# A change to a kernel

A Trainium2 kernel in Tile for eight cores. Each change is traced through the code before it is run; then its result is given, and at the end why.

## The inputs

From the reference program:

~~~python
D_MODEL = 1024
BATCH = 1
SEQ = 256
DEPTH = 1
CHUNK = 64
N_META = 16
EPS = 1e-6
DN_HEADS = 8
DN_HEAD_DIM = 128
DN_QK = DN_HEADS * DN_HEAD_DIM
DN_V = DN_HEADS * DN_HEAD_DIM
CONV_WIDTH = 4
GLA_HEADS = 4
GLA_KEY_DIM = 128
GLA_VAL_DIM = 256
GLA_QK = GLA_HEADS * GLA_KEY_DIM
GLA_V = GLA_HEADS * GLA_VAL_DIM
GLA_RANK = 16
GLA_TAU = 16.0
N_GROUPS = 8
EXPERTS_PER_GROUP = 8
N_EXPERTS = N_GROUPS * EXPERTS_PER_GROUP
TOP_K = 2
D_EXPERT = 512
MOE_BLOCK = 256
IN_SPLITS = (DN_QK, DN_QK, DN_V, DN_V, DN_HEADS, DN_HEADS,
             GLA_QK, GLA_QK, GLA_V, GLA_V, GLA_RANK, D_MODEL, D_MODEL)
D_IN = sum(IN_SPLITS)
kernel_name = 'streaming_hybrid_deltanet_gla_hmoe'
_drawn_inputs = setup_float32
def setup_float32(seed: int = 0) -> dict:
    key = jax.random.key(0)
    ks = jax.random.split(key, 24)
    def nrm(k, shape, scale):
        return jax.random.normal(k, shape, jnp.float32) * scale
    def gain(k, shape):
        return 1.0 + 0.05 * jax.random.normal(k, shape, jnp.float32)
    dt = jnp.exp(jax.random.uniform(ks[5], (DEPTH, DN_HEADS), jnp.float32,
                                    minval=float(np.log(1e-3)), maxval=float(np.log(1e-1))))
    return {
        'x': nrm(ks[0], (BATCH, SEQ, D_MODEL), 1.0),
        'meta_tokens': nrm(ks[1], (N_META, D_MODEL), 1.0),
        'norm_mix': gain(ks[2], (DEPTH, D_MODEL)),
        'w_in': nrm(ks[3], (DEPTH, D_MODEL, D_IN), D_MODEL ** -0.5),
        'conv_dn': nrm(ks[4], (DEPTH, CONV_WIDTH, DN_QK * 2 + DN_V), CONV_WIDTH ** -0.5),
        'a_log': jnp.log(jax.random.uniform(ks[6], (DEPTH, DN_HEADS), jnp.float32, minval=1.0, maxval=16.0)),
        'dt_bias': dt + jnp.log(-jnp.expm1(-dt)),
        'norm_head_dn': gain(ks[7], (DEPTH, DN_HEAD_DIM)),
        'w_proj_dn': nrm(ks[8], (DEPTH, DN_V, D_MODEL), DN_V ** -0.5),
        'w_alpha': nrm(ks[9], (DEPTH, GLA_RANK, GLA_QK), GLA_RANK ** -0.5),
        'b_alpha': nrm(ks[10], (DEPTH, GLA_QK), 0.1),
        'norm_head_gla': gain(ks[11], (DEPTH, GLA_VAL_DIM)),
        'w_proj_gla': nrm(ks[12], (DEPTH, GLA_V, D_MODEL), GLA_V ** -0.5),
        'w_out': nrm(ks[13], (DEPTH, D_MODEL, D_MODEL), D_MODEL ** -0.5),
        'norm_ffn': gain(ks[14], (DEPTH, D_MODEL)),
        'w_group': nrm(ks[15], (DEPTH, D_MODEL, N_GROUPS), D_MODEL ** -0.5),
        'b_group': nrm(ks[16], (DEPTH, N_GROUPS), 0.01),
        'w_router': nrm(ks[17], (DEPTH, D_MODEL, N_EXPERTS), D_MODEL ** -0.5),
        'b_router': nrm(ks[18], (DEPTH, N_EXPERTS), 0.01),
        'w1': nrm(ks[19], (DEPTH, N_EXPERTS, D_MODEL, D_EXPERT), D_MODEL ** -0.5),
        'w3': nrm(ks[20], (DEPTH, N_EXPERTS, D_MODEL, D_EXPERT), D_MODEL ** -0.5),
        'w2': nrm(ks[21], (DEPTH, N_EXPERTS, D_EXPERT, D_MODEL), D_EXPERT ** -0.5),
        'norm_final': gain(ks[22], (D_MODEL,)),
    }
def setup_float32(seed=0):
    import zlib
    import numpy as np
    out = dict(_drawn_inputs(seed))
    spreads = {}
    factors = {'b_group': 5.026, 'b_router': 13.187, 'norm_head_gla': 2.69}
    for name, (base, spread) in spreads.items():
        noise = np.random.default_rng([zlib.crc32(name.encode()), seed]).standard_normal(out[name].shape)
        drawn = base * np.exp(spread * noise) if base else spread * noise
        out[name] = __import__('jax').numpy.asarray(drawn.astype(out[name].dtype))
    for name, factor in factors.items():
        out[name] = (out[name] * factor).astype(out[name].dtype)
    return out
def setup_inputs():
    return {k: jnp.asarray(v).astype(jnp.bfloat16) for k, v in setup_float32(0).items()}
~~~

## The kernel

This version passes the check below. Parts that the changes do not touch are left out, as marked.

~~~python
import numpy as np
from concourse import bass, mybir
F32 = mybir.dt.float32
BF = mybir.dt.bfloat16
HF = mybir.dt.float16
U32 = mybir.dt.uint32
I32 = mybir.dt.int32
AF = mybir.ActivationFunctionType
OP = mybir.AluOpType
AX = mybir.AxisListType
ALLC = ("core_a", "core_b", "hbm")
D = 1024
EPS = 1e-6
CAP = 64
GROUPS = [list(range(8))]
DUMP = None
# ... lines 17 to 33 left out
class Arena:
    def __init__(self, pool, size):
        self.pool, self.holes, self.held = pool, [(0, size)], {}
    def tile(self, shape, dt, name, top=False):
        n = mybir.dt.size(dt)
        for d in shape[1:]:
            n *= d
        n = -(-n // 32) * 32
        holes = list(enumerate(self.holes))
        for i, (o, sz) in holes[::-1] if top else holes:
            if sz >= n:
                if top:
                    self.holes[i:i + 1] = [(o, sz - n)] if sz > n else []
                    o = o + sz - n
                else:
                    self.holes[i:i + 1] = [(o + n, sz - n)] if sz > n else []
                t = self.pool.tile(shape, dt, name=name, offset=o)
                assert name not in self.held, name
                self.held[name] = (o, n)
                return t
        raise ValueError("arena full: %s %d %s" % (name, n, self.holes))
    def free(self, *names):
        for nm in names:
            self.holes.append(self.held.pop(nm))
        self.holes.sort()
        merged = []
        for o, n in self.holes:
            if merged and merged[-1][0] + merged[-1][1] == o:
                merged[-1] = (merged[-1][0], merged[-1][1] + n)
            else:
                merged.append((o, n))
        self.holes = merged
# ... lines 66 to 80 left out
def kernel(tc, ins, outs):
# ... lines 82 to 84 left out
    V, S, G, T = nc.vector, nc.scalar, nc.gpsimd, nc.tensor
    out = outs[0]
    sq = nc.sync
# ... lines 88 to 90 left out
    es = contextlib.ExitStack()
    with es:
        cp = es.enter_context(tc.tile_pool(name="const", bufs=1))
        ps = es.enter_context(tc.tile_pool(name="ps", bufs=7, space=bass.MemoryType.PSUM))
        psy = es.enter_context(tc.tile_pool(name="psy", bufs=1, space=bass.MemoryType.PSUM))
        mp = Arena(es.enter_context(tc.tile_pool(name="arena", bufs=1)), ARENA_BYTES)
        def bank(dt=F32):
            return ps.tile([128, 512 if dt == F32 else 1024], dt, tag="b", name="bk")
        def nosync(inst, *after):
            for a in after:
                tc.add_manual_dep(inst.ins, a.ins.name, mybir.DependencyInfo(mybir.DependencyClass.NoSync, mybir.DependencyReason.DATA), reason="issue order")
            return inst
# ... lines 103 to 107 left out
        S.dma_start(out=x_m[:], in_=ins["meta_tokens"][:, :])
        rwa = cp.tile([20, 128], BF, name="rwa")
        S.dma_start(out=rwa[0:8, :], in_=ins["norm_mix"][0, :].rearrange("(k p) -> k p", p=128))
# ... lines 111 to 114 left out
        G.dma_start(out=cb[:].rearrange("p a b -> p (a b)"), in_=ctab[:, :])
        Cb = {n: cb[:, k, :] for k, n in enumerate(cnames)}
        pid = nc.sync.partition_id()
        gpid = nc.gpsimd.partition_id()
# ... lines 119 to 121 left out
        def paced(dma, depth):
            if len(flight) >= depth:
                tc.add_manual_dep(dma.ins, flight[-depth].ins.name, mybir.DependencyInfo(mybir.DependencyClass.Sync, mybir.DependencyReason.DATA), reason="pacing")
            flight.append(dma)
        def late(inst):
            return tc.keep_in_program_order(inst)
        def wload(name, off, n):
            w = mp.tile([128, 8, n], BF, name="w_" + name)
            paced(sq.dma_start(out=w[:], in_=ins["w_in"][0, :, bass.ds(off, n)].rearrange("(k p) c -> p k c", p=128)), 3)
# ... lines 131 to 142 left out
        w_pd = mp.tile([128, 8, 128], BF, name="w_pd")
        paced(sq.dma_start(out=w_pd[:], in_=ins["w_proj_dn"][0].rearrange("(k p) c -> p k c", p=128)), 3)
        w_pg = mp.tile([128, 8, 128], BF, name="w_pg")
        paced(sq.dma_start(out=w_pg[:], in_=ins["w_proj_gla"][0].rearrange("(k p) c -> p k c", p=128)), 3)
        w_o = mp.tile([128, 8, 128], BF, name="w_o")
        paced(sq.dma_start(out=w_o[:], in_=ins["w_out"][0].rearrange("(k p) c -> p k c", p=128)), 3)
        x_s = mp.tile([128, 2, 128], BF, name="x_s")
        V.tensor_copy(x_s[:], x_t[:, :, bass.ds(vpid * 128, 128)])
        w_ab = mp.tile([128, 8, 2], BF, name="w_ab")
        w_al = cp.tile([16, 128], BF, name="w_al")
        rwb = cp.tile([12, 128], BF, name="rwb")
        ald = cp.tile([128, 2], BF, name="ald")
# ... lines 155 to 162 stand in the diff
            for s in range(3):
                G.dma_start(out=rwa[8 + 4 * s:12 + 4 * s, :], in_=ins["conv_dn"][0, :, bass.ds(s * 1024 + gpid * 128, 128)])
            G.dma_start(out=w_ab[:, :, 0:1], in_=ins["w_in"][0, :, bass.ds(4096 + gpid, 1)].rearrange("(k p) c -> p k c", p=128))
            G.dma_start(out=w_ab[:, :, 1:2], in_=ins["w_in"][0, :, bass.ds(4104 + gpid, 1)].rearrange("(k p) c -> p k c", p=128))
            G.dma_start(out=ald[:, 0:1], in_=ins["a_log"][:, :].partition_broadcast(128).rearrange("p a b -> p (a b)"))
            G.dma_start(out=ald[:, 1:2], in_=ins["dt_bias"][:, :].partition_broadcast(128).rearrange("p a b -> p (a b)"))
            G.dma_start(out=w_lr[:], in_=ins["w_in"][0, :, 7184:7200].rearrange("(k p) c -> p k c", p=128))
            G.dma_start(out=w_al[:], in_=ins["w_alpha"][0])
            G.dma_start(out=rwb[0:8, :], in_=ins["norm_ffn"][0, :].rearrange("(k p) -> k p", p=128))
            G.dma_start(out=rwb[8:9, :], in_=ins["norm_head_dn"][0:1, :])
            G.dma_start(out=rwb[9:10, :], in_=ins["norm_head_gla"][0:1, :])
            G.dma_start(out=rwb[10:11, :], in_=ins["b_alpha"][0:1, :])
            G.dma_start(out=rwb[11:12, :], in_=ins["norm_ffn"][0:1, bass.ds(gpid * 128, 128)])
            G.dma_start(out=w_r[:, 0:8], in_=ins["w_group"][0])
# ... lines 177 to 183 stand in the diff
        we = {}
        def stream(limit=24, reserve=0, after=None):
            while todo and len(we) < limit and mp.room(8192 + reserve):
                nm, e = todo.pop(0)
                w = mp.tile([128, 8, 512] if nm != "w2" else [128, 4, D], BF, name="%s_%d" % (nm, e), top=True)
                src = ins[nm][0, e].rearrange("(k p) f -> p k f", p=128)
                if (nm, e) == ("w2", 7):
                    dma = sq.dma_start(out=w[:, 0:2], in_=src[:, 0:2])
                    nosync(dma, flight[-1])
                    paced(dma, 2)
                    dma = sq.dma_start(out=w[:, 2:4], in_=src[:, 2:4])
                else:
                    dma = sq.dma_start(out=w[:], in_=src)
# ... lines 197 to 199 left out
                if flight:
                    nosync(dma, flight[-1])
                paced(dma, 2)
                we[nm, e] = w
        stream(10)
        epsc = cp.tile([128, 1], F32, name="epsc")
        V.memset(epsc[:], EPS)
        onesb = cp.tile([128, 128], BF, name="onesb")
        V.memset(onesb[:], 1.0)
        onesf = cp.tile([128, 128], F32, name="onesf")
        V.memset(onesf[:], 1.0)
        idb = Cb["id"]
        idh = cp.tile([128, 128], HF, name="idh")
        V.tensor_copy(idh[:], idb)
        C = {}
        for n in ("id", "ui", "pair"):
            C[n] = cp.tile([128, 128], F32, name="f_" + n)
            V.tensor_copy(C[n][:], Cb[n])
            C[n] = C[n][:]
        lm = cp.tile([128, 7, 128], BF, name="lm")
        usb = cp.tile([128, 128], BF, name="usb")
        V.tensor_scalar(usb[:], Cb["lev"], 0.0, None, OP.is_ge)
        seg = cp.tile([128, L], F32, name="seg")
# ... lines 223 to 227 left out
        iof = cp.tile([128, 64], F32, name="iof")
        G.iota(iof[:], [[1, 64]], base=0, channel_multiplier=0, allow_small_or_imprecise_dtypes=True)
        slot = cp.tile([128, 8], F32, name="slot")
# ... lines 231 to 233 left out
        def exp_(o, i, **kw):
            return S.activation(o, i, AF.Exp, **kw)
# ... lines 236 to 241 left out
        def rsqrt_(o, i, scale, n=128):
            S.activation(o, i, AF.Ln, scale=scale, bias=epsc[:n, :])
            return exp_(o, o, scale=-0.5)
        XT = [x_m[:, :], x_t[:, 0, :], x_t[:, 1, :]]
        junk = cp.tile([128, D], BF, name="junk")
# ... lines 247 to 270 left out
        ENG = mybir.EngineType
        ms = tc.manual_schedule(engines={ENG.PE, ENG.Activation, ENG.DVE, ENG.Pool})
# ... lines 273 to 281 left out
        for nm in "kqv":
# ... lines 283 to 436 left out
        colb = cp.tile([128, 12], F32, name="colb")
        V.tensor_copy(colb[:], tp[:, 0:12])
        DC = {}
        def level_a(lv):
            st_ = {"lv": lv, "ts": [t for t in (1, 2, 0) if 1 << lv < NN[t]], "nd": {}, "p": {}}
            for t in st_["ts"]:
                n = NN[t]
                st_["nd"][t] = mp.tile([n, 2, n], HF, name="D%d_%d" % (t, lv))
                st_["p"][t] = bank(HF if lv == 0 else F32)
                if lv == 0:
                    T.transpose(st_["p"][t][0:n, 0:n], ams[t, 0], idh[0:n, 0:n])
# ... lines 448 to 450 left out
        def level_b(st_):
            lv = st_["lv"]
            st_["Q"] = {}
            for t in st_["ts"]:
                n = NN[t]
                if lv == 0:
                    V.tensor_tensor(st_["nd"][t][0:n, 1, :], idb[0:n, 0:n], ams[t, 0], OP.subtract)
                else:
                    q = mp.tile([n, n], HF, name="Q%d_%d" % (t, lv))
                    S.copy(q[0:n, 0:n], st_["p"][t][0:n, 0:n])
                    st_["Q"][t] = q
        def level_c(st_):
            lv = st_["lv"]
            for t in st_["ts"]:
                n = NN[t]
                nd = st_["nd"][t]
                if lv == 0:
                    V.tensor_tensor(nd[0:n, 0, :], idb[0:n, 0:n], st_["p"][t][0:n, 0:n], OP.subtract)
                else:
                    dc, q = DC[t], st_["Q"][t]
                    p1 = bank()
                    T.matmul(p1[0:n, 0:n], dc[0:n, 1, :], q[0:n, 0:n], start=True, stop=True)
                    if 2 << lv >= n:
                        V.tensor_tensor(nd[0:n, 0, :], dc[0:n, 0, :], p1[0:n, 0:n], OP.subtract)
                    else:
# ... lines 476 to 481 stand in the diff
        pgq = projT(W["gq"], lo=16)
        level_c(lv)
        qnT = ft("qnT", L, HF)
# ... lines 485 to 490 stand in the diff
        zst[0][0]()
        lv = level_a(1)
        S.activation(lab[:], pla[:, 0:L], AF.Abs, bias=colb[:, 10:11])
        level_b(lv)
        V.tensor_scalar(la[:], pla[:, 0:L], colb[:, 10:11], None, OP.add)
        pgk = projT(W["gk"])
        exp_(lab[:], lab[:], scale=-1.0)
        level_c(lv)
        ln1p_(lab[:], lab[:])
# ... lines 500 to 507 left out
        V.scalar_tensor_tensor(la[:], la[:], 0.0, lab[:], OP.min, OP.subtract)
# ... lines 509 to 512 left out
        V.tensor_tensor_scan(bb[:], seg[:], la[:], 0.0, OP.mult, OP.add)
# ... lines 514 to 523 left out
        G.tensor_tensor(dm[:], b4, b4[:, :, 31:32].to_broadcast([128, 4, 64]), OP.subtract)
        dl = ft("dl")
        V.tensor_scalar(dl[:, 0:16], bb[:, 0:16], bb[:, 15:16], None, OP.subtract)
        V.tensor_tensor(dl[:, 16:L].rearrange("p (c j) -> p c j", j=64), b4, b4[:, :, 63:64].to_broadcast([128, 4, 64]), OP.subtract)
# ... lines 528 to 570 left out
        def dn_ops(t, e):
            n = NN[t]
            if e is S:
                S.activation(kb_tok[t][0:n, :], tpn[t][0:n, 0:128], AF.Copy, scale=bec[0:n, t:t + 1])
                S.activation(kd_tok[t][0:n, :], tpn[t][0:n, 0:128], AF.Copy, scale=eld[0:n, t:t + 1])
                S.activation(vb[t][0:n, :], tpn[t][0:n, 128:256], AF.Copy, scale=beta[0:n, t:t + 1])
# ... lines 577 to 587 left out
        T.transpose(tp[0:16, 0:128], kdT[:, 0:16], idh[:])
        T.transpose(tp[:, 128:256], kdT[:, 16:144], idh[:])
        T.transpose(tp[:, 256:384], kdT[:, 144:272], idh[:])
# ... lines 591 to 600 left out
        exp_(Eb[:], gcb[:])
        S.copy(gv[:, 1, :], pgv[1][:, 0:256])
        for t in (1, 2):
            pqk[t] = bank()
            T.matmul(pqk[t][:, 0:128], knT[:, OFF[t]:OFF[t] + 128], qnT[:, OFF[t]:OFF[t] + 128], start=True, stop=True)
        level_c(lv)
        Dtb = {t: DC[t][0:NN[t], 0, :] for t in range(3)}
        dn_ops(2, V)
        for t in (1, 2):
            dT[t] = ft("dT%d" % t, 128)
            V.tensor_scalar(dT[t][:], gcb[:, OFF[t]:OFF[t] + 128], gcc[:, t:t + 1], 0.0, OP.subtract, OP.min)
            exp_(dT[t][:], dT[t][:])
# ... lines 613 to 618 stand in the diff
        for c in range(4):
            sf[c], sb[c] = ft("sf%d" % c, 256), ft("sfb%d" % c, 256, BF)
        nwT = {}
        pw = {}
        for t in (1, 2):
            pw[t] = bank()
            T.matmul(pw[t][:, 0:128], kb_tok[t][:], Dtb[t], start=True, stop=True)
        pv0 = bank()
        T.matmul(pv0[0:16, 0:128], Dtb[0], vb[0][0:16, :], start=True, stop=True)
        ps0 = bank()
        T.matmul(ps0[:, 0:256], kd_m[:], gvm[:], start=True, stop=True)
        for t in (1, 2):
            nwT[t] = ft("nwT%d" % t, 128, HF)
            S.activation(nwT[t][:], pw[t][:, 0:128], AF.Copy, scale=-1.0)
# ... lines 633 to 639 left out
        Sn0, Snb0, Snb1 = ft("Sn0", 128), ft("Snb0", 128, BF), ft("Snb1", 128, BF)
# ... lines 641 to 656 left out
        V.scalar_tensor_tensor(Snb1[:], Sn0[:], Eb[:, e:e + 1], pS1[:, 0:128], OP.mult, OP.add)
# ... lines 658 to 690 left out
        pat = {}
        for t in range(2):
            pat[t] = bank()
            T.matmul(pat[t][:, 0:128], ke[:, t * 128:(t + 1) * 128], qe[:, t * 128:(t + 1) * 128], start=True, stop=True)
        at = {}
        for t in range(2):
            at[t] = ft("at%d" % t, 128, HF)
            V.tensor_tensor(at[t][:], pat[t][:, 0:128], Cb["gm"], OP.mult)
# ... lines 699 to 705 left out
        oT = mp.tile([128, 2, 256], HF, name="oT")
# ... lines 707 to 709 left out
        for t, do in ((0, do1), (1, do2)):
            od = ft("od%d" % t, 128, HF)
            V.scalar_tensor_tensor(od[:], do[:], dn_s[t + 1][:, 1:2], szr[:, t, 0, :], OP.mult, OP.mult)
            T.transpose(tpo[:, t * 128:(t + 1) * 128], od[:], idh[:])
        for t in range(2):
            og = ft("og%d" % t, 128, HF)
            V.scalar_tensor_tensor(og[:], pog[t][:, bass.ds(own, 128)], g_s[t][:, 1:2], szr[:, t, 1, :], OP.mult, OP.mult)
            T.transpose(tpg[:, t * 128:(t + 1) * 128], og[:], idh[:])
        S.activation(oT[:, 0, :], tpo[:, 0:256], AF.Copy, scale=colb[:, 8:9])
        o_last = V.tensor_scalar(oT[:, 1, :], tpg[:, 0:256], colb[:, 9:10], None, OP.mult)
        if DUMP:
            DUMP("oT", oT[:])
        sig = {}
        pgt_ = {}
        for nm in ("gd", "gg"):
            pgt_[nm] = projT(W[nm], lo=16)
            sig[nm] = ft("sig" + nm, 256)
        for a_, b_ in zip(sig_steps(sig["gd"][:], pgt_["gd"][:, 0:256]), sig_steps(sig["gg"][:], pgt_["gg"][:, 0:256])):
# ... lines 728 to 734 stand in the diff
        for t in range(2):
            T.transpose(tp[:, t * 128:(t + 1) * 128], x_s[:, t, :], idb[:])
# ... lines 737 to 747 stand in the diff
            if gate is not None:
                prev = T.matmul(pw_[:, 0:8], onesb[:], gate, start=True, stop=True)
            for _ in range(n):
                m = T.matmul(pw_[:], onesb[:], lm[:, 0:4, :], start=True, stop=True)
# ... lines 752 to 759 stand in the diff
        pg = bank()
        for k in range(8):
            T.matmul(pd[:, 0:256], w_pd[:, k, :], G1[:, k, 0:256], start=(k == 0), stop=(k == 7))
        for k in range(8):
            T.matmul(pg[:, 0:256], w_pg[:, k, :], G1[:, k, 256:512], start=(k == 0), stop=(k == 7))
        m1 = mp.tile([128, 256], F32, name="m1")
        V.tensor_tensor(m1[:], pd[:, 0:256], sig["gd"][:], OP.mult)
        m2 = mp.tile([128, 256], F32, name="m2")
        V.tensor_tensor(m2[:], pg[:, 0:256], sig["gg"][:], OP.mult)
        mg = mp.tile([128, 256], HF, name="mg")
# ... lines 770 to 782 stand in the diff
        V.tensor_tensor(hsT[:], p[:, 0:256], xsT[:], OP.add)
        p = bank()
# ... lines 785 to 940 stand in the diff
                for nm in ("w1", "w3", "w2"):
# ... lines 942 to 1034 stand in the diff
~~~

## The check

Each version is built for the chip and then run in the instruction-level simulator with its race detector on. The run must end, and the outputs must be finite and agree with the reference within bounds. A version can fail by a data race, a semaphore race, a deadlock, NaN or inf, wrong values, a read of memory that it has not written, or a refusal by the build. The simulator fills memory that was never written with NaN and refuses most reads of bytes that still belong to an earlier tile. Tile gives a tile its slot at its first write; tiles of one tag take their slots in the order in which the code first writes them, while other ready work may be reordered; a deadlock over slots is found when the kernel is built. The race detector takes semaphore waits and drains, with what follows from them, as order. Queue order serves between TensorE's matmuls and transposes, except in the row-tile case below; on another engine it does not order a compute instruction's write after an earlier compute instruction's read, whatever the distance. It also counts as data races, when nothing orders them, two engines on one PSUM bank and 32-partition quadrant, reads included; two matmuls from different row tiles of one tiling mode into one bank and quadrant; and two Pool instructions in which different Q7 cores both read or both write the same 16 partitions, the cores being counted from each operand's start partition. A wait on an engine's compute instruction covers its earlier compute instructions. Most reads of SBUF or PSUM bytes last written under another tensor's name are refused, padding included.

## Change 1, to the kernel above

~~~diff
--- before.py
+++ after.py
@@ -155,8 +155,8 @@
         w_r = cp.tile([128, 72], BF, name="w_r")
         b_r = cp.tile([128, 72], BF, name="b_r")
         g_fin = cp.tile([128, 512], BF, name="g_fin")
-        pidoh = cp.tile([128, 8], F32, name="pidoh")
-        eye8 = nc.inline_tensor(np.eye(8, dtype=np.float32), name="eye8")
+        pidc = cp.tile([128, 1], F32, name="pidc")
+        ranks = nc.inline_tensor(np.arange(8, dtype=np.float32)[:, None], name="ranks")
         w_lr = mp.tile([128, 8, 16], BF, name="w_lr")
         W["lr"] = w_lr
         with nc.allow_non_contiguous_dma(reason="small vectors"):
@@ -177,7 +177,7 @@
             G.dma_start(out=w_r[:, 8:72], in_=ins["w_router"][0])
             G.dma_start(out=b_r[:, 0:8], in_=ins["b_group"][0, :].partition_broadcast(128))
             G.dma_start(out=b_r[:, 8:72], in_=ins["b_router"][0, :].partition_broadcast(128))
-            G.dma_start(out=pidoh[:], in_=eye8[bass.ds(gpid, 1), :].rearrange("a b -> (a b)").partition_broadcast(128))
+            G.dma_start(out=pidc[:], in_=ranks[bass.ds(gpid, 1), :].rearrange("a b -> (a b)").partition_broadcast(128))
             G.dma_start(out=g_fin[0:64, :], in_=ins["norm_final"][0:512].partition_broadcast(64))
             G.dma_start(out=g_fin[64:128, :], in_=ins["norm_final"][512:1024].partition_broadcast(64))
         todo = [(nm, e) for e in range(8) for nm in ("w1", "w3", "w2")]
@@ -476,6 +476,17 @@
                         T.matmul(p1[0:n, n:2 * n], q[0:n, 0:n], dc[0:n, 1, :], start=True, stop=True)
                         V.tensor_tensor(nd[0:n], dc[0:n], p1[0:n, 0:2 * n].rearrange("p (a b) -> p a b", a=2), OP.subtract)
             DC.update(st_["nd"])
+        class Gather:
+            def __init__(self, *dst):
+                self.dst = dst
+                self.es = contextlib.ExitStack()
+                self.cc = self.es.enter_context(tc.collective(replica_groups=GROUPS, shared_outs=list(dst), sems=len(dst)))
+            def send(self, *srcs):
+                pat = srcs[-1]
+                incs = [self.cc.remote_dma_broadcast_einops(d, s_, remote_sem=r, repeat=pat) for d, s_, r in zip(self.dst, srcs, self.cc.sems)]
+                for d, r, inc in zip(self.dst, self.cc.sems, incs):
+                    self.cc.wait_inc(r, inc, acquire=[d])
+                self.es.close()
         lv = level_a(0)
         level_b(lv)
         zevac(1)
@@ -485,6 +496,7 @@
         V.scalar_tensor_tensor(qnT[:], sil["q"][:], 128.0 ** -0.5, ri["q"][:], OP.mult, OP.mult)
         conv("v")
         mp.free(*[a + b for a in ("xc", "y", "sg", "sil", "sqq", "ri", "w_") for b in "kq"], "w_v", "x_t", "x_m", "xn", "gb0", "gb1", "gb2", "de0", "de1", "de2")
+        G1 = mp.tile([128, 8, 512], HF, name="G1")
         pla = bank()
         T.matmul(pla[:, 0:L], w_al[:], lrT[:], start=True, stop=True)
         la, lab, bb = ft("la"), ft("lab"), ft("bb")
@@ -613,6 +625,7 @@
             G.tensor_tensor(dT[t][:], dT[t][:], Cb["ui"], OP.mult)
         qdT = ft("qdT", L, HF)
         G.tensor_tensor(qdT[:], qnT[:], Eb[:], OP.mult)
+        ag1 = Gather(G1[:])
         exp_(eq[:], dmf, scale=1.0 / 16)
         exp_(ek[:], dmf, scale=-1.0 / 16)
         sb, sf = {}, {}
@@ -728,7 +741,7 @@
             a_()
             b_()
         ms.__exit__(None, None, None)
-        keep = ("oT", "siggd", "siggg", "w_pd", "w_pg", "w_o", "x_s")
+        keep = ("oT", "G1", "siggd", "siggg", "w_pd", "w_pg", "w_o", "x_s")
         mp.free(*[n for n in mp.held if n not in keep and n[:3] not in ("w1_", "w2_", "w3_")])
         tp = bank(BF)
         xsT = mp.tile([128, 256], F32, name="xsT")
@@ -737,11 +750,6 @@
         V.tensor_copy(xsT[:], tp[:, 0:256])
         gw = cp.tile([128, 72], F32, name="gw")
         V.tensor_scalar(gw[:], w_r[:], colb[:, 11:12], None, OP.mult)
-        def allgather(dst, src, pat):
-            with tc.collective(replica_groups=GROUPS, shared_outs=[dst], sems=1) as cc:
-                (recv,) = cc.sems
-                inc = cc.remote_dma_broadcast_einops(dst, src, remote_sem=recv, repeat=pat)
-                cc.wait_inc(recv, inc, acquire=[dst])
         def keep_warm(n, gate=None):
             pw_ = bank()
             prev = None
@@ -752,8 +760,7 @@
                 if prev is not None:
                     nosync(m, prev)
                 prev = m
-        G1 = mp.tile([128, 8, 512], HF, name="G1")
-        allgather(G1[:], oT[:].rearrange("p a b -> p (a b)"), "R p f -> S p R f")
+        ag1.send(oT[:].rearrange("p a b -> p (a b)"), "R p f -> S p R f")
         stream(len(we) + 2, after=o_last)
         keep_warm(10)
         pd = bank()
@@ -770,13 +777,14 @@
         mg_i = V.tensor_tensor(mg[:], m1[:], m2[:], OP.add)
         mp.free("G1", "oT", "siggd", "siggg", "m1", "m2", "w_pd", "w_pg")
         G2 = mp.tile([128, 8, 256], HF, name="G2")
-        allgather(G2[:], mg[:], "R p f -> S p R f")
+        Gather(G2[:]).send(mg[:], "R p f -> S p R f")
         stream(len(we) + 1, after=mg_i)
-        pay = mp.tile([128, 274], F32, name="pay")
-        payh = pay[:, 0:128].bitcast(HF)
-        hs = mp.tile([128, 2, 128], F32, name="hs")
+        pay = mp.tile([128, 202], F32, name="pay")
+        payh = pay[:, 0:200].bitcast(HF)
         hsT = mp.tile([128, 256], F32, name="hsT")
         keep_warm(7)
+        ms = tc.manual_schedule(engines={ENG.PE, ENG.Activation, ENG.DVE})
+        ms.__enter__()
         p = bank()
         for k in range(8):
             T.matmul(p[:, 0:256], w_o[:, k, :], G2[:, k, :], start=(k == 0), stop=(k == 7))
@@ -785,156 +793,137 @@
         for t in range(2):
             for k in range(8):
                 T.matmul(p[:, t * 128:(t + 1) * 128], G2[:, k, t * 128:(t + 1) * 128], w_o[:, k, :], start=(k == 0), stop=(k == 7))
-        lg = pay[:, 128:274].rearrange("p (t c) -> p t c", t=2)
         prt = bank()
         for t in range(2):
             T.matmul(prt[:, t * 72:(t + 1) * 72], hsT[:, t * 128:(t + 1) * 128], gw[:], start=True, stop=True)
-        V.tensor_tensor(hs[:].rearrange("p t c -> p (t c)"), p[:, 0:256], x_s[:].rearrange("p t c -> p (t c)"), OP.add)
-        V.tensor_copy(lg[:, :, 0:72], prt[:, 0:144].rearrange("p (t c) -> p t c", t=2))
-        for t in range(2):
-            S.activation(junk[:, 0:128], hs[:, t, :], AF.Square, accum_out=lg[:, t, 72:73])
-        pay_i = V.tensor_copy(payh, hs[:].rearrange("p t c -> p (t c)"))
-        mp.free("G2", "w_o", "x_s", "hs", "hsT", "xsT")
-        G3 = mp.tile([128, 8, 274], F32, name="G3")
+        V.tensor_tensor(payh[:, 0:256], p[:, 0:256], x_s[:].rearrange("p t c -> p (t c)"), OP.add)
+        for t in range(2):
+            S.activation(junk[:, 0:128], payh[:, t * 128:(t + 1) * 128], AF.Square, accum_out=pay[:, 200 + t:201 + t])
+        pay_i = V.tensor_copy(payh[:, 256:400], prt[:, 0:144])
+        mp.free("G2", "w_o", "x_s", "hsT", "xsT")
+        G3 = mp.tile([128, 8, 202], F32, name="G3")
         keep_warm(6)
-        allgather(G3[:], pay[:], "R p f -> S p R f")
+        Gather(G3[:]).send(pay[:], "R p f -> S p R f")
         stream(24, 50000, after=pay_i)
         h2 = G3[:, :, 0:128].bitcast(HF).rearrange("p r (t c) -> p r t c", t=2)
-        Lg = mp.tile([128, 146], F32, name="Lg")
-        V.tensor_reduce(Lg[:], G3[:, :, 128:274].rearrange("p r c -> p c r"), AX.X, OP.add)
-        Lg3 = Lg[:].rearrange("p (t c) -> p t c", t=2)
-        if DUMP:
-            DUMP("Lg", Lg[:])
-        rs = mp.tile([128, 2], F32, name="rs")
-        rsqrt_(rs[:], Lg3[:, :, 72], 1.0 / D)
-        lo = mp.tile([128, 2, 72], F32, name="lo")
-        hn = mp.tile([128, 8, 2, 128], HF, name="hn")
-        mx = mp.tile([128, 2, 8], F32, name="mx")
-        mi = mp.tile([128, 2, 8], U32, name="mi")
-        jk8 = mp.tile([128, 8], F32, name="jk8")
-        gsum = mp.tile([128, 2], F32, name="gsum")
-        nm_ = mp.tile([128, 2], F32, name="nm_")
-        gi = mp.tile([128, 2], F32, name="gi")
-        oh = mp.tile([128, 2, 8], F32, name="oh")
-        for t in range(2):
-            V.scalar_tensor_tensor(lo[:, t, :], Lg3[:, t, 0:72], rs[:, t:t + 1], b_r[:], OP.mult, OP.add)
-            S.activation(hn[:, :, t, :], h2[:, :, t, :], AF.Copy, scale=rs[:, t:t + 1])
+        def st2(name, shape=(), dt=F32):
+            return mp.tile([128, 2] + list(shape), dt, name=name)
+        def per8(a):
+            return a.unsqueeze(2).to_broadcast([128, 2, 8])
+        def iof8(n=8):
+            return iof[:, 0:n].unsqueeze(1).to_broadcast([128, 2, n])
+        plg = bank()
+        for r in range(8):
+            T.matmul(plg[:, 0:144], idh[:], G3[:, r, 128:200].bitcast(HF), start=(r == 0), stop=(r == 7))
+        plg3 = plg[:, 0:144].rearrange("p (t c) -> p t c", t=2)
+        ssr, rs = st2("ssr"), st2("rs")
+        V.tensor_reduce(ssr[:], G3[:, :, 200:202].rearrange("p r t -> p t r"), AX.X, OP.add)
+        rsqrt_(rs[:], ssr[:], 1.0 / D)
+        lo = st2("lo", [72])
+        mx, mi = st2("mx", [8]), st2("mi", [8], U32)
+        gi, oh, nm_, mine, mr = st2("gi"), st2("oh", [8], BF), st2("nm_"), st2("mine"), st2("mr")
+        for t in range(2):
+            V.scalar_tensor_tensor(lo[:, t, 0:8], plg3[:, t, 0:8], rs[:, t:t + 1], b_r[:, 0:8], OP.mult, OP.add)
+        for t in range(2):
             V.max(mx[:, t, :], lo[:, t, 0:8])
+        for t in range(2):
             V.max_index(mi[:, t, :], mx[:, t, :], lo[:, t, 0:8])
         V.tensor_copy(gi[:], mi[:, :, 0])
+        V.tensor_tensor(oh[:], iof8(), per8(gi[:]), OP.is_equal)
+        p = bank()
+        T.matmul(p[:, 0:8], usb[:], oh[:, 0, :], start=True, stop=True)
+        T.matmul(p[:, 8:16], usb[:], oh[:, 1, :], start=True, stop=False)
+        T.matmul(p[:, 8:16], onesb[:], oh[:, 0, :], start=False, stop=True)
+        p2 = bank()
+        T.matmul(p2[:, 0:8], onesb[:], oh[:, 0, :], start=True, stop=False)
+        T.matmul(p2[:, 0:8], onesb[:], oh[:, 1, :], start=False, stop=True)
+        V.tensor_scalar(mine[:], gi[:], pidc[:], None, OP.is_equal)
+        V.tensor_tensor(mr[:], mine[:], rs[:], OP.mult)
         V.tensor_scalar(nm_[:], mx[:, :, 0], -1.0, None, OP.mult)
-        for t in range(2):
-            V.tensor_scalar(oh[:, t, :], iof[:, 0:8], gi[:, t:t + 1], None, OP.is_equal)
-            rexp0 = exp_(jk8[:], lo[:, t, 0:8], bias=nm_[:, t:t + 1], accum_out=gsum[:, t:t + 1])
-        gw_ = mp.tile([128, 2], F32, name="gw_")
-        V.reciprocal(gw_[:], gsum[:])
-        em = mp.tile([128, 2, 8, 8], F32, name="em")
-        V.tensor_tensor(em[:], lo[:, :, 8:72].rearrange("p t (g e) -> p t g e", g=8),
-                        oh[:].unsqueeze(3).to_broadcast([128, 2, 8, 8]), OP.mult)
-        ei = mp.tile([128, 2, 8], F32, name="ei")
-        V.tensor_reduce(ei[:], em[:].rearrange("p t g e -> p t e g"), AX.X, OP.add)
-        mx2 = mp.tile([128, 2, 8], F32, name="mx2")
-        mi2 = mp.tile([128, 2, 8], U32, name="mi2")
-        for t in range(2):
-            V.max(mx2[:, t, :], ei[:, t, :])
-            V.max_index(mi2[:, t, :], mx2[:, t, :], ei[:, t, :])
-        ti = mp.tile([128, 2, 2], F32, name="ti")
-        V.tensor_copy(ti[:], mi2[:, :, 0:2])
-        dv = mp.tile([128, 2], F32, name="dv")
-        V.tensor_tensor(dv[:], mx2[:, :, 1], mx2[:, :, 0], OP.subtract)
-        rexp = [exp_(dv[:], dv[:])]
-        g12 = mp.tile([128, 2, 2], F32, name="g12")
-        V.tensor_scalar(g12[:, :, 0], dv[:], 1.0, None, OP.add)
-        V.reciprocal(g12[:, :, 0], g12[:, :, 0])
-        V.tensor_tensor(g12[:, :, 0], g12[:, :, 0], gw_[:], OP.mult)
-        V.tensor_tensor(g12[:, :, 1], g12[:, :, 0], dv[:], OP.mult)
-        gt = mp.tile([128, 2, 8], F32, name="gt")
-        gt2 = mp.tile([128, 2, 8], F32, name="gt2")
-        for t in range(2):
-            V.tensor_scalar(gt[:, t, :], iof[:, 0:8], ti[:, t, 0:1], g12[:, t, 0:1], OP.is_equal, OP.mult)
-            V.tensor_scalar(gt2[:, t, :], iof[:, 0:8], ti[:, t, 1:2], g12[:, t, 1:2], OP.is_equal, OP.mult)
-        V.tensor_tensor(gt[:], gt[:], gt2[:], OP.add)
-        ohb = mp.tile([128, 2, 8], BF, name="ohb")
-        V.tensor_copy(ohb[:], oh[:])
-        p = bank()
-        T.matmul(p[:, 0:8], usb[:], ohb[:, 0, :], start=True, stop=True)
-        T.matmul(p[:, 8:16], usb[:], ohb[:, 1, :], start=True, stop=False)
-        T.matmul(p[:, 8:16], onesb[:], ohb[:, 0, :], start=False, stop=True)
-        p2 = bank()
-        T.matmul(p2[:, 0:8], onesb[:], ohb[:, 0, :], start=True, stop=False)
-        T.matmul(p2[:, 0:8], onesb[:], ohb[:, 1, :], start=False, stop=True)
-        keep_warm(6, ohb[:, 0, :])
+        keep_warm(2)
+        cu, sl = st2("cu", [8]), st2("sl")
+        V.tensor_tensor(cu[:], p[:, 0:16].rearrange("p (t g) -> p t g", t=2), oh[:], OP.mult)
+        V.tensor_reduce(sl[:], cu[:], AX.X, OP.add)
         cnt = mp.tile([128, 1], F32, name="cnt")
-        V.tensor_reduce(cnt[:], p2[:, 0:8], AX.X, OP.max)
         cnti = mp.tile([128, 1], I32, name="cnti")
-        V.tensor_copy(cnti[:], cnt[:])
-        cu = mp.tile([128, 2, 8], F32, name="cu")
-        V.tensor_tensor(cu[:], p[:, 0:16].rearrange("p (t g) -> p t g", t=2), oh[:], OP.mult)
-        sl = mp.tile([128, 2], F32, name="sl")
-        V.tensor_reduce(sl[:], cu[:], AX.X, OP.add)
-        V.tensor_tensor(cu[:], oh[:], pidoh[:].unsqueeze(1).to_broadcast([128, 2, 8]), OP.mult)
-        mine = mp.tile([128, 2], F32, name="mine")
-        V.tensor_reduce(mine[:], cu[:], AX.X, OP.add)
-        key = mp.tile([128, 2], F32, name="key")
-        V.scalar_tensor_tensor(key[:], sl[:], 1.0, mine[:], OP.add, OP.mult)
-        V.tensor_scalar(key[:], key[:], -1.0, None, OP.add)
-        if DUMP:
-            DUMP("gt", gt[:])
-            DUMP("key", key[:])
-            DUMP("gi", gi[:])
-        gth = mp.tile([128, 2, 8], HF, name="gth")
-        V.tensor_copy(gth[:], gt[:])
-        nblk = nc.values_load(cnti[0:1, 0:1], min_val=0, max_val=256)
+        jk8, gsum, gw_ = mp.tile([128, 8], F32, name="jk8"), st2("gsum"), st2("gw_")
+        em, ei = st2("em", [8, 8]), st2("ei", [8])
+        mx2, mi2 = st2("mx2", [8]), st2("mi2", [8], U32)
+        ti, dv, g12 = st2("ti", [2]), st2("dv"), st2("g12", [2])
+        gt, gt2, gth = st2("gt", [8]), st2("gt2", [8]), st2("gth", [8], HF)
+        rexp = []
+        def gates_a():
+            for t in range(2):
+                V.scalar_tensor_tensor(lo[:, t, 8:72], plg3[:, t, 8:72], rs[:, t:t + 1], b_r[:, 8:72], OP.mult, OP.add)
+            V.tensor_tensor(em[:], lo[:, :, 8:72].rearrange("p t (g e) -> p t g e", g=8),
+                            oh[:].unsqueeze(3).to_broadcast([128, 2, 8, 8]), OP.mult)
+            V.tensor_reduce(ei[:], em[:].rearrange("p t g e -> p t e g"), AX.X, OP.add)
+            for t in range(2):
+                V.max(mx2[:, t, :], ei[:, t, :])
+            V.tensor_tensor(dv[:], mx2[:, :, 1], mx2[:, :, 0], OP.subtract)
+            for t in range(2):
+                exp_(jk8[:], lo[:, t, 0:8], bias=nm_[:, t:t + 1], accum_out=gsum[:, t:t + 1])
+            rexp.append(exp_(dv[:], dv[:]))
+        def gates_b():
+            for t in range(2):
+                V.max_index(mi2[:, t, :], mx2[:, t, :], ei[:, t, :])
+            V.tensor_copy(ti[:], mi2[:, :, 0:2])
+            V.reciprocal(gw_[:], gsum[:])
+            V.tensor_scalar(g12[:, :, 0], dv[:], 1.0, None, OP.add)
+            V.reciprocal(g12[:, :, 0], g12[:, :, 0])
+            V.tensor_tensor(g12[:, :, 0], g12[:, :, 0], gw_[:], OP.mult)
+            V.tensor_tensor(g12[:, :, 1], g12[:, :, 0], dv[:], OP.mult)
+            V.tensor_tensor(gt[:], iof8(), per8(ti[:, :, 0]), OP.is_equal)
+            V.tensor_tensor(gt2[:], iof8(), per8(ti[:, :, 1]), OP.is_equal)
+            V.tensor_tensor(gt[:], gt[:], per8(g12[:, :, 0]), OP.mult)
+            V.tensor_tensor(gt2[:], gt2[:], per8(g12[:, :, 1]), OP.mult)
+            V.tensor_tensor(gth[:], gt[:], gt2[:], OP.add)
+            V.tensor_reduce(cnt[:], p2[:, 0:8], AX.X, OP.max)
+            V.tensor_copy(cnti[:], cnt[:])
         ob = mp.tile([128, 2, D], BF, name="ob")
         RES = 16384
-        silus = []
         def moe(b):
             before = set(mp.held)
             X = "_b%d" % b
             def mt(shape, dt, name):
                 return mp.tile(shape, dt, name=name + X)
             if b:
-                kb_ = mt([128, 2], F32, "key")
-                V.tensor_scalar(kb_[:], key[:], -float(b * CAP), None, OP.add)
                 sb_ = mt([128, 2], F32, "slb")
                 V.tensor_scalar(sb_[:], sl[:], -float(b * CAP), None, OP.add)
             else:
-                kb_, sb_ = key, sl
+                sb_ = sl
+            selr = mt([128, 2, CAP], HF, "selr")
             sel = mt([128, 2, CAP], BF, "sel")
             for t in range(2):
-                V.tensor_scalar(sel[:, t, :], iof[:], kb_[:, t:t + 1], None, OP.is_equal)
-            p = bank()
-            for k in range(8):
-                for t in range(2):
-                    T.matmul(p[:, k * CAP:(k + 1) * CAP], hn[:, k, t, :], sel[:, t, :], start=(t == 0), stop=(t == 1))
+                V.tensor_scalar(selr[:, t, :], iof[:], sb_[:, t:t + 1], mr[:, t:t + 1], OP.is_equal, OP.mult)
             xg = mt([128, 8, CAP], HF, "xg")
-            V.tensor_tensor(xg[:], p[:].rearrange("p (k s) -> p k s", k=8), colb[:, 0:8].unsqueeze(2).to_broadcast([128, 8, CAP]), OP.mult)
-            p = bank()
+            px = {}
+            for h in range(2):
+                px[h] = bank()
+                for k in range(4):
+                    for t in range(2):
+                        T.matmul(px[h][:, k * CAP:(k + 1) * CAP], h2[:, h * 4 + k, t, :], selr[:, t, :], start=(t == 0), stop=(t == 1))
+            if b == 0:
+                gates_a()
+            for h in range(2):
+                V.tensor_tensor(xg[:, h * 4:(h + 1) * 4, :], px[h][:, 0:256].rearrange("p (k s) -> p k s", k=4),
+                                colb[:, h * 4:h * 4 + 4].unsqueeze(2).to_broadcast([128, 4, CAP]), OP.mult)
+            if b == 0:
+                gates_b()
             for t in range(2):
-                T.matmul(p[0:64, 0:8], sel[:, t, :], gth[:, t, :], start=(t == 0), stop=(t == 1))
-            gsl = mt([64, 8], F32, "gsl")
-            V.tensor_copy(gsl[:], p[0:64, 0:8])
+                V.tensor_scalar(sel[:, t, :], iof[:], sb_[:, t:t + 1], mine[:, t:t + 1], OP.is_equal, OP.mult)
             Y = psy.tile([128, 512], F32, tag="Y", name="Y")
-            for h in range(2):
-                for t in range(2):
-                    T.matmul(Y[h * 64:(h + 1) * 64, :], sel[:, t, :], h2[:, h * 4:(h + 1) * 4, t, :],
-                             start=(t == 0), stop=False)
             if b == 0:
                 stream(reserve=RES)
             v1 = mt([128, 2], F32, "v1")
-            V.tensor_scalar(v1[:], sb_[:], 0.0, None, OP.is_ge)
             v2 = mt([128, 2], F32, "v2")
-            V.tensor_scalar(v2[:], sb_[:], float(CAP), None, OP.is_lt)
-            V.tensor_tensor(v1[:], v1[:], v2[:], OP.mult)
             pos = mt([128, 2], F32, "pos")
-            V.scalar_tensor_tensor(pos[:], gi[:], float(CAP), sb_[:], OP.mult, OP.add)
-            V.scalar_tensor_tensor(pos[:], pos[:], 1.0, v1[:], OP.add, OP.mult)
-            V.tensor_scalar(pos[:], pos[:], -1.0, None, OP.add)
-            posb = mt([128, 2, 128], F32, "posb")
-            pT = mt([128, 2, 128], F32, "pT")
+            posb = mt([128, 2, 128], HF, "posb")
+            pT = mt([128, 256], F32, "pT")
             us = mt([128, 8, 256], BF, "us")
-            pre_si = nosync(S.preload_act_table_set("silu_and_others"), *rexp) if b == 0 else late(S.preload_act_table_set("silu_and_others"))
-            ph, hid = {}, {}
+            gsl = mt([64, 8], F32, "gsl")
+            late(S.preload_act_table_set("silu_and_others"))
+            ph, hid, hT_ = {}, {}, {}
             def load(e):
                 if b == 0:
                     return
@@ -942,93 +931,131 @@
                     w = mp.tile([128, 8, 512] if nm != "w2" else [128, 4, D], BF, name="%s_%d%s" % (nm, e, X), top=True)
                     sq.dma_start(out=w[:], in_=ins[nm][0, e].rearrange("(k p) f -> p k f", p=128))
                     we[nm, e] = w
-            def up(e):
-                ph[e] = bank()
-                for k in range(8):
+            def up(e, ks, lo_=0, hi=512):
+                for k in ks:
                     for a, nm in ((0, "w1"), (1, "w3")):
-                        T.matmul(ph[e][a * 64:(a + 1) * 64, :], xg[:, k, :], we[nm, e][:, k, :], start=(k == 0), stop=(k == 7))
-                si = mt([64, 512], F32, "si%d" % e)
-                silus.append(nosync(S.activation(si[:], ph[e][0:64, :], AF.Silu), pre_si))
-                hid[e] = mt([64, 512], BF, "hid%d" % e)
-                V.scalar_tensor_tensor(hid[e][:], si[:], gsl[:, e:e + 1], ph[e][64:128, :], OP.mult, OP.mult)
+                        T.matmul(ph[e][a * 64:(a + 1) * 64, lo_:hi], xg[:, k, :], we[nm, e][:, k, lo_:hi], start=(k == 0), stop=(k == 7))
+            def act(e, lo_=0, hi=512):
+                n = hi - lo_
+                si = mt([64, n], F32, "si%d_%d" % (e, lo_))
+                S.activation(si[:], ph[e][0:64, lo_:hi], AF.Silu)
+                hid[e, lo_] = mt([64, n], BF, "hid%d_%d" % (e, lo_))
+                V.scalar_tensor_tensor(hid[e, lo_][:], si[:], gsl[:, e:e + 1], ph[e][64:128, lo_:hi], OP.mult, OP.mult)
+            def turn(e, lo_=0, hi=512):
+                n = (hi - lo_) // 128
+                pt = bank(BF)
+                for f in range(n):
+                    T.transpose(pt[:, f * 64:(f + 1) * 64], hid[e, lo_][:, f * 128:(f + 1) * 128], idb[0:64, 0:64])
+                h_ = mt([128, n, CAP], BF, "hidT%d_%d" % (e, lo_))
+                V.tensor_copy(h_[:].rearrange("p f s -> p (f s)"), pt[:, 0:n * 64])
+                for f in range(n):
+                    hT_[e, lo_ // 128 + f] = h_[:, f, :]
+                mp.free("si%d_%d%s" % (e, lo_, X), "hid%d_%d%s" % (e, lo_, X))
             def down(e):
-                pt = bank(BF)
-                for f in range(4):
-                    T.transpose(pt[:, f * 64:(f + 1) * 64], hid[e][:, f * 128:(f + 1) * 128], idb[0:64, 0:64])
-                hT_ = mt([128, 4, CAP], BF, "hidT%d" % e)
-                V.tensor_copy(hT_[:].rearrange("p f s -> p (f s)"), pt[:, 0:256])
                 for f in range(4):
                     for h in range(2):
-                        T.matmul(Y[h * 64:(h + 1) * 64, :], hT_[:, f, :], we["w2", e][:, f, h * 512:(h + 1) * 512],
+                        T.matmul(Y[h * 64:(h + 1) * 64, :], hT_[e, f], we["w2", e][:, f, h * 512:(h + 1) * 512],
                                  start=False, stop=(e == 7 and f == 3))
                 sfx = "" if b == 0 else X
                 mp.free("w1_%d%s" % (e, sfx), "w3_%d%s" % (e, sfx), "w2_%d%s" % (e, sfx))
-                for nm in ("si", "hid", "hidT"):
-                    mp.free("%s%d%s" % (nm, e, X))
+                mp.free(*[n for n in mp.held if n.startswith("hidT%d_" % e)])
                 if b == 0:
                     stream(reserve=RES)
-            with tc.manual_schedule(engines={ENG.PE}):
-                load(0)
-                for e in range(8):
-                    if e < 7:
-                        load(e + 1)
-                    up(e)
-                    if 0 < e < 7:
-                        down(e - 1)
-                    if e == 6:
-                        down(6)
-                    if e == 2:
-                        pp = bank()
-                        for t in range(2):
-                            V.tensor_scalar(posb[:, t, :], onesf[:], pos[:, t:t + 1], None, OP.mult)
-                            T.matmul(pp[:, t * 128:(t + 1) * 128], posb[:, t, :], C["id"], start=True, stop=True)
-                        V.tensor_copy(pT[:].rearrange("p t c -> p (t c)"), pp[:, 0:256])
+            load(0)
+            for e in range(7):
+                load(e + 1)
+                ph[e] = bank()
+                up(e, range(0, 6))
+                if e:
+                    turn(e - 1)
+                up(e, range(6, 8))
+                if e == 0:
+                    pg_ = bank()
+                    for t in range(2):
+                        T.matmul(pg_[0:64, 0:8], sel[:, t, :], gth[:, t, :], start=(t == 0), stop=(t == 1))
+                    V.tensor_copy(gsl[:], pg_[0:64, 0:8])
+                act(e)
+                if e:
+                    down(e - 1)
+                else:
+                    for t in range(2):
+                        for h in range(2):
+                            T.matmul(Y[h * 64:(h + 1) * 64, :], sel[:, t, :], h2[:, h * 4:(h + 1) * 4, t, :], start=(t == 0), stop=False)
+                    V.tensor_scalar(v1[:], sb_[:], 0.0, None, OP.is_ge)
+                    V.tensor_scalar(v2[:], sb_[:], float(CAP), None, OP.is_lt)
+                    V.tensor_tensor(v1[:], v1[:], v2[:], OP.mult)
+                    V.scalar_tensor_tensor(pos[:], gi[:], float(CAP), sb_[:], OP.mult, OP.add)
+                    V.scalar_tensor_tensor(pos[:], pos[:], 1.0, v1[:], OP.add, OP.mult)
+                    V.tensor_scalar(pos[:], pos[:], -1.0, None, OP.add)
+                    for t in range(2):
+                        V.tensor_scalar(posb[:, t, :], onesf[:], pos[:, t:t + 1], None, OP.mult)
+                if e == 1:
+                    pp = bank()
+                    for t in range(2):
+                        T.matmul(pp[:, t * 128:(t + 1) * 128], posb[:, t, :], idh[:], start=True, stop=True)
+                    V.tensor_copy(pT[:], pp[:, 0:256])
+                if 2 <= e <= 5:
+                    for r in (2 * e - 4, 2 * e - 3):
+                        V.tensor_scalar(us[:, r, :], pT[:], slot[:, r:r + 1], None, OP.is_equal)
+            ph[7] = bank()
+            up(7, range(8), 0, 256)
+            act(7, 0, 256)
+            turn(6)
+            up(7, range(8), 256, 512)
+            act(7, 256, 512)
+            down(6)
+            turn(7, 0, 256)
+            turn(7, 256, 512)
+            down(7)
+            fo = mt([128, 512], HF, "fo")
+            sy = mt([128, 1], F32, "sy")
+            syh = mt([128, 2], BF, "syh")
+            G4 = mt([128, 8, 512], HF, "G4")
+            S4 = mt([128, 8, 2], BF, "S4")
+            ag4 = Gather(G4[:], S4[:])
+            V.tensor_tensor(fo[:], Y[:], g_fin[:], OP.mult)
+            S.activation(junk[:, 0:512], Y[:], AF.Square, accum_out=sy[:])
+            late(S.preload_act_table_set("natural_log_exp_and_others"))
+            V.tensor_copy(syh[:, 0:1], sy[:])
+            V.tensor_tensor(syh[:, 1:2], sy[:], syh[:, 0:1], OP.subtract)
+            ag4.send(fo[:], syh[:], "R p f -> S p R f")
+            keep_warm(12)
+            po = {}
+            for t in range(2):
+                for h in range(2):
+                    po[t, h] = bank()
+                for r in range(8):
+                    for h in range(2):
+                        T.matmul(po[t, h][:], us[h * 64:(h + 1) * 64, r, t * 128:(t + 1) * 128], G4[h * 64:(h + 1) * 64, r, :],
+                                 start=(r == 0), stop=(r == 7))
+                if t == 0:
+                    pr = bank()
+                    for t_ in range(2):
                         for r in range(8):
-                            V.tensor_scalar(us[:, r, :], pT[:].rearrange("p t c -> p (t c)"), slot[:, r:r + 1], None, OP.is_equal)
-                down(7)
-                fo = mt([128, 512], HF, "fo")
-                sy = mt([128, 1], F32, "sy")
-                syh = mt([128, 2], BF, "syh")
-                V.tensor_tensor(fo[:], Y[:], g_fin[:], OP.mult)
-                S.activation(junk[:, 0:512], Y[:], AF.Square, accum_out=sy[:])
-                late(S.preload_act_table_set("natural_log_exp_and_others"))
-                V.tensor_copy(syh[:, 0:1], sy[:])
-                V.tensor_tensor(syh[:, 1:2], sy[:], syh[:, 0:1], OP.subtract)
-                G4 = mt([128, 8, 512], HF, "G4")
-                S4 = mt([128, 8, 2], BF, "S4")
-                allgather(G4[:], fo[:], "R p f -> S p R f")
-                allgather(S4[:], syh[:], "R p f -> S p R f")
-                keep_warm(12)
-                po = {}
-                for t in range(2):
-                    for h in range(2):
-                        po[t, h] = bank()
-                        for r in range(8):
-                            T.matmul(po[t, h][:], us[h * 64:(h + 1) * 64, r, t * 128:(t + 1) * 128], G4[h * 64:(h + 1) * 64, r, :],
-                                     start=(r == 0), stop=(r == 7))
-                    if t == 0:
-                        pr = bank()
-                        for t_ in range(2):
-                            for r in range(8):
-                                T.matmul(pr[:, 2 * t_:2 * t_ + 2], us[:, r, t_ * 128:(t_ + 1) * 128], S4[:, r, :], start=(r == 0), stop=(r == 7))
-                        sst = mt([128, 2], F32, "sst")
-                        rst = mt([128, 2], F32, "rst")
-                        V.tensor_reduce(sst[:], pr[:, 0:4].rearrange("p (t c) -> p t c", t=2), AX.X, OP.add)
-                        rsqrt_(rst[:], sst[:], 1.0 / D)
-                    for h in range(2):
-                        o = ob[:, t, h * 512:(h + 1) * 512]
-                        if b:
-                            V.scalar_tensor_tensor(o, po[t, h][:], rst[:, t:t + 1], o, OP.mult, OP.add)
-                        elif h:
-                            S.activation(o, po[t, h][:], AF.Copy, scale=rst[:, t:t + 1])
-                        else:
-                            V.tensor_scalar(o, po[t, h][:], rst[:, t:t + 1], None, OP.mult)
-                        (S if h and b == 0 else sq).dma_start(out=out[0, t * 128:(t + 1) * 128, h * 512:(h + 1) * 512], in_=o)
+                            T.matmul(pr[:, 2 * t_:2 * t_ + 2], us[:, r, t_ * 128:(t_ + 1) * 128], S4[:, r, :], start=(r == 0), stop=(r == 7))
+                    sst = mt([128, 2], F32, "sst")
+                    rst = mt([128, 2], F32, "rst")
+                    V.tensor_reduce(sst[:], pr[:, 0:4].rearrange("p (t c) -> p t c", t=2), AX.X, OP.add)
+                    rsqrt_(rst[:], sst[:], 1.0 / D)
+                for h in range(2):
+                    o = ob[:, t, h * 512:(h + 1) * 512]
+                    if b:
+                        V.scalar_tensor_tensor(o, po[t, h][:], rst[:, t:t + 1], o, OP.mult, OP.add)
+                    elif h:
+                        S.activation(o, po[t, h][:], AF.Copy, scale=rst[:, t:t + 1])
+                    else:
+                        V.tensor_scalar(o, po[t, h][:], rst[:, t:t + 1], None, OP.mult)
+                    (S if h and b == 0 else sq).dma_start(out=out[0, t * 128:(t + 1) * 128, h * 512:(h + 1) * 512], in_=o)
             mp.free(*[n for n in mp.held if n not in before and n[:3] not in ("w1_", "w2_", "w3_")])
         moe(0)
+        ms.__exit__(None, None, None)
+        nblk = nc.values_load(cnti[0:1, 0:1], min_val=0, max_val=256)
         with tc.If(nblk > CAP):
-            moe(1)
+            with tc.manual_schedule(engines={ENG.PE, ENG.Activation, ENG.DVE}):
+                moe(1)
             with tc.If(nblk > 2 * CAP):
-                moe(2)
+                with tc.manual_schedule(engines={ENG.PE, ENG.Activation, ENG.DVE}):
+                    moe(2)
                 with tc.If(nblk > 3 * CAP):
-                    moe(3)
+                    with tc.manual_schedule(engines={ENG.PE, ENG.Activation, ENG.DVE}):
+                        moe(3)
~~~

### Trace

1. Hunks in order.
 - `pidoh`/`eye8` become `pidc` [128,1] and `ranks` [8,1], with the matching Pool DMA.
 - A `Gather` class replaces `allgather`. `G1` is allocated early, `ag1` opens its collective mid-kernel, and "G1" joins `keep`.
 - `pay` shrinks from 274 to 202 words; logits travel as fp16; `hs` goes; PE, Activation and DVE are in manual order from there.
 - Routing is rewritten: `plg` summed on PE, `mr`/`mine`/`oh`, `gates_a`, `gates_b`.
 - `moe`: `selr`, two `px` banks, split `up`/`act`/`turn`/`down`, expert 7 in halves, `posb` in fp16, `us` spread over e=2..5, `ag4` with two destinations.
 - `values_load` follows `moe(0)`; the later blocks get their own manual schedules.

2. `pidc`: `ranks[bass.ds(gpid, 1), :]` is [1,1], flattened to [1], broadcast to [128,1]. All 128 partitions are written before `V.tensor_scalar(mine[:], gi[:], pidc[:], ...)`. It is an fp32 pointer scalar against fp32 `gi`, which is legal. No printed reader of `pidoh` or `eye8` remains.

3. Payload bytes. `pay[:, 0:200].bitcast(HF)` gives 400 halves: 0..255 from the residual add, 256..399 (144 logits) from `prt`. Words 200 and 201 come from `accum_out` at t=0 and 1. All 202 words are written. Receivers use words 0:128 (256 halves), 128:200 (144 halves) and 200:202, which matches. The logit partials lose fp16 precision, roughly 2^-11 relative, and are summed in fp32 in PSUM through `idh`. A near tie could flip an expert, but no printed number shows one.

4. Does the new selection equal the old? Old: iof == (sl+1)*mine-1. New: (iof == sl)*mine, where `mine` is 0 or 1. With sl=5, mine=1, column 5 is 1 both ways; with mine=0 the old key is -1 and the new product is 0. `selr` multiplies by `mr` = mine*rs, so h2·selr gives the normalised row that `hn` gave. For b=1, `sb_` = sl-64 also agrees. Equivalent.

5. `plg` accumulates r=0..7 with start only at r=0, in its own bank. The `p` groups are 0:8 closed, then 8:16 with a start that clears bits but not data; the Trainium skill's PSUM page says first_mm clears bits over the bank while unwritten bytes keep their data. Columns 0:8 never accumulate again. In `px[h]`, four 64-column groups finish one after another.

6. Bank slots, with seven under tag "b". From `plg`: plg 1, p 2, p2 3, warm 4, px0 5, px1 6, ph0 7, then `pg_` is the eighth and needs one of these slots free. Is plg's last reader already ordered? It is in `gates_a`, which stands in DVE order before the xg products that up(0) needs. ph1 and turn(0)'s `pt` come next: p is read by `cu` earlier, and p2's reader `cnt` is in `gates_b`, before `gsl`. No circular wait appears.

7. DVE order in `moe(0)`: selr, gates_a, xg, gates_b, sel, gsl, hid0. PE order: px, up(0), `pg_`, Y init. up(0) needs xg only; `pg_` needs sel and gth; gsl needs `pg_`; hid0 needs gsl and the Silu. ACT runs two exps and the dv exp, then the Silu table preload, then the Silu. `gates_b` waits on ACT's gsum and dv, whose inputs DVE has already produced by the end of `gates_a`. Everything points forward.

8. Middle trip e=3: up k=0..5, turn(2), up k=6,7, act(3), down(2). The transposes go to their own bank between parts of an open group, so ph[3]'s bits are not touched. hid2 was written in the prior trip. down(2) adds to Y, opened after act(0) with start at t=0 for both halves, which lie in different quadrants. `us` gets r=2 and 3; e=2..5 covers 0..7, and `pT` is written at e=1.

9. Expert 7: up(7) on 0:256, act, turn(6), then up(7) on 256:512 into the same bank with start=True. Could PE collide with ACT and DVE reading columns 0:256? All are accesses of one tensor `ph[7]`, and Tile serializes a same-bank pair of engines within a tensor, so PE waits. Does that wait close a loop? act(7,0) needs only up(7,0) and gsl, and stands on DVE before turn(6)'s copy. The second start clears the bits of finished columns, not their data. Closed.

10. Names: `si7_256_b0` is freed as "si%d_%d%s", and hid likewise. `hidT7_0` and `hidT7_256` are both freed by prefix "hidT7_". hT_ indices for expert 7 are 0,1 and 2,3. down(6) moves after up(7); by then experts 0..5 are freed, so the stream needs room for two experts, 48 KiB, which no printed total contradicts.

11. `posb` in fp16: positions run from -1 to at most 7*64+63=511, exact. `idh` matches the dtype. `pT` is flat [128,256], and `us` [128,8,256] agrees.

12. `ag1`: `G1` is placed after the listed names are freed, and its collective opens after `qdT`. Between opening and `send` no printed line writes G1, and `keep` stops the bulk free from releasing it. The first manual schedule ends before the collective closes; the builder's view of that is not printed. Growth is 8192 bytes in that phase, and the total cannot be formed.

13. `ag4` pairs G4 with sems[0] and S4 with sems[1], separate semaphores; both broadcasts start and then each is waited with its own acquire. `fo` and `syh` are written before `send`. G4 and S4 are read only after it.

14. `cnti` is written in `gates_b` and allocated before `moe(0)`'s `before` set, so the end free spares it and `values_load` finds it. `mine`, `mr`, `sl`, `gi`, `G3` and `gth` survive likewise for b=1..3. `load(e+1)` there precedes each use.

15. Weighing: no fault followed from the printed lines. Residual risks are fp16 logits, the early G1 collective and unsummed space. The riskiest new access is up(7)'s second half beside act(7,0), closed by same-tensor bank ordering on `ph[7]`. The forecast is a pass.

Verdict before the run: it passes the check (chance of passing: 75 in 100).

### Result

The version passed the check.

## Why change 1 passed

A near version produced NaN or inf:

~~~text
concourse.bass_interp.WorkerFailure: Worker process crashed during simulation: 2 (exit code 1), 3 (exit code 1), 4 (exit code 1), 5 (exit code 1)
Worker 2 raised bass_rust.NonfiniteError: pay_1066 has 7 nan elements, 0.0135365099009901%
(The other workers' errors are in this exception's `raised`, and on stderr.)
~~~

From that version to this one (the hunks that bear on the fault; 2 others are left out):

~~~diff
--- before.py
+++ after.py
@@ -780,5 +780,6 @@
         Gather(G2[:]).send(mg[:], "R p f -> S p R f")
         stream(len(we) + 1, after=mg_i)
-        pay = mp.tile([128, 404], HF, name="pay")
+        pay = mp.tile([128, 202], F32, name="pay")
+        payh = pay[:, 0:200].bitcast(HF)
         hsT = mp.tile([128, 256], F32, name="hsT")
         keep_warm(7)
@@ -796,14 +797,14 @@
         for t in range(2):
             T.matmul(prt[:, t * 72:(t + 1) * 72], hsT[:, t * 128:(t + 1) * 128], gw[:], start=True, stop=True)
-        V.tensor_tensor(pay[:, 0:256], p[:, 0:256], x_s[:].rearrange("p t c -> p (t c)"), OP.add)
-        for t in range(2):
-            S.activation(junk[:, 0:128], pay[:, t * 128:(t + 1) * 128], AF.Square, accum_out=pay[:, 400 + 2 * t:402 + 2 * t].bitcast(F32))
-        pay_i = V.tensor_copy(pay[:, 256:400], prt[:, 0:144])
+        V.tensor_tensor(payh[:, 0:256], p[:, 0:256], x_s[:].rearrange("p t c -> p (t c)"), OP.add)
+        for t in range(2):
+            S.activation(junk[:, 0:128], payh[:, t * 128:(t + 1) * 128], AF.Square, accum_out=pay[:, 200 + t:201 + t])
+        pay_i = V.tensor_copy(payh[:, 256:400], prt[:, 0:144])
         mp.free("G2", "w_o", "x_s", "hsT", "xsT")
-        G3 = mp.tile([128, 8, 404], HF, name="G3")
+        G3 = mp.tile([128, 8, 202], F32, name="G3")
         keep_warm(6)
         Gather(G3[:]).send(pay[:], "R p f -> S p R f")
         stream(24, 50000, after=pay_i)
-        h2 = G3[:, :, 0:256].rearrange("p r (t c) -> p r t c", t=2)
+        h2 = G3[:, :, 0:128].bitcast(HF).rearrange("p r (t c) -> p r t c", t=2)
         def st2(name, shape=(), dt=F32):
             return mp.tile([128, 2] + list(shape), dt, name=name)
~~~

The easiest break was `pay`, which packs fp16 data and fp32 sums of squares into one tile. The near version declared it `[128, 404], HF` and wrote the sums through `.bitcast(F32)`. The message counts 7 NaN as 0.01354 percent, so the total is 51712 = 128 × 404: the whole tile judged as fp16. Two sums on each of 128 partitions give 256 fp32 words. A word's low half is mantissa bits, and about 1 in 32 such halves has an all-ones fp16 exponent, so about 8 are expected. Likely the 7 are these; the message names no element or instruction.

The rule: the finiteness check reads each operand in the dtype of the view through which it is read. The send reads `pay[:]` without a bitcast, so there it is the tile's declared dtype.

`pay = mp.tile([128, 202], F32, name="pay")` with `payh` as the HF view holds. A pair of halves reads as non-finite fp32 only if its upper half has an all-ones fp16 exponent, that is, is itself non-finite. Words 200 and 201 are true fp32. `G3` is declared F32 likewise. The bytes sent are the same in both versions, so the near failure points to the checker, not to bad data; no chip was run.

The trace in hindsight. Step 3 came nearest: it recounts correctly that all 202 words are written and that the receivers' ranges match. It did not ask in which dtype the send reads `pay[:]`, which is where the near version failed, and step 15 put the riskiest access at `ph[7]` instead. The pass settles, for the simulator, the doubts over fp16 logits, the early `G1` collective and unsummed space. Step 12 rested on builder behaviour that is not printed, and its space total could not be formed.

To carry over. When a change packs two dtypes into one tile by bitcast, check that every word is finite in the dtype of each view through which it is read, a send of the whole tile included: finite fp16 pairs are finite as fp32, but fp32 words split into fp16 halves may look like NaN to the simulator.
